# A change to a kernel

A Trainium2 kernel in Tile. Each change is traced through the code before it is run; then its result is given, and at the end why.

## The inputs

From the reference program:

~~~python
D_MODEL = 1024
BATCH = 1
SEQ = 256
DEPTH = 1
DEC_BATCH = 1
DEC_SEQ = 1024
PAST_LEN = 128
SG_HEADS = 4
SG_WIDTH = D_MODEL // 2
SG_HEAD_DIM = SG_WIDTH // SG_HEADS
SG_CHUNK = 128
GLA_HEADS = 4
GLA_K_WIDTH = D_MODEL // 4
GLA_V_WIDTH = D_MODEL // 2
GLA_DK = GLA_K_WIDTH // GLA_HEADS
GLA_DV = GLA_V_WIDTH // GLA_HEADS
GLA_CHUNK = 64
GLA_GATE_RANK = 16
GLA_GATE_NORMALIZER = 16.0
SPLIT_SIZES = (SG_WIDTH, SG_WIDTH, GLA_K_WIDTH, GLA_K_WIDTH, GLA_V_WIDTH, GLA_V_WIDTH, GLA_GATE_RANK, GLA_GATE_RANK)
SPLIT_IDX = tuple(int(i) for i in np.cumsum(SPLIT_SIZES)[:-1])
IN_COLS = int(sum(SPLIT_SIZES))
D_MIX = SG_WIDTH + GLA_V_WIDTH
D_FF = ((8 * D_MODEL // 3 + 127) // 128) * 128
CONV_WIDTH = 3
N_MOD = 6
EPS = 1e-6
kernel_name = "hymba_style_sg_gla_bidir_encoder"
_first_inputs = setup_inputs
_narrow_inputs = setup_inputs
~~~

The reference program's inputs, by name, type and shape:

~~~text
x_prompt: float32 [1, 256, 1024]
x_sample: float32 [1, 1024, 1024]
c_prompt: float32 [1, 1024]
c_sample: float32 [1, 1024]
w_ada: float32 [1, 1024, 6144]
b_ada: float32 [1, 6144]
g_pre_mix: float32 [1, 1024]
g_post_mix: float32 [1, 1024]
g_pre_ffn: float32 [1, 1024]
g_post_ffn: float32 [1, 1024]
w_in: float32 [1, 1024, 2592]
w_s: float32 [1, 4, 128, 128]
b_s: float32 [1, 4, 128]
g_vn: float32 [1, 512]
g_out_a: float32 [1, 512]
w_gf: float32 [1, 16, 256]
b_gf: float32 [1, 256]
w_gb: float32 [1, 16, 256]
b_gb: float32 [1, 256]
g_out_b: float32 [1, 512]
w_out: float32 [1, 1024, 1024]
w_up: float32 [1, 1024, 5632]
w_conv: float32 [1, 3, 5632]
b_conv: float32 [1, 5632]
w_down: float32 [1, 2816, 1024]
~~~

## The kernel

This version passes the check below. Parts that the changes do not touch are left out, as marked.

~~~python
from contextlib import ExitStack
import concourse.bass as bass
import concourse.tile as tile
from concourse import mybir
from concourse.masks import make_identity
from concourse._compat import with_exitstack
F32 = mybir.dt.float32
F32R = mybir.dt.float32r
BF16 = mybir.dt.bfloat16
U8 = mybir.dt.uint8
AF = mybir.ActivationFunctionType
ALU = mybir.AluOpType
PSUM = bass.MemoryType.PSUM
DRAM = bass.MemoryType.DRAM
P = 128
D = 1024
KT = 8
NTOK = 1280
NT = 10
NH = 4
CH = 64
DFF = 2816
NFF = DFF // P
EPS = 1e-6
QKL_BLOCKS = ((0, 256), (256, 512), (768, 512))
CFG = {"mix": 0, "s0": 2, "s3": 6, "s2": 11, "s1": 12, "mxl": 4, "pm": 8, "mt": 1, "ms": (2, 4, 6), "warm": 16, "h2": 7, "pmm": 4, "ml": 4, "mx8": 20}
@with_exitstack
def encoder_kernel(ctx: ExitStack, tc: tile.TileContext, x_prompt, x_sample, c_prompt, c_sample,
# ... lines 29 to 33 left out
    def pool(name, bufs=1, side="left", space=None):
        if space is None:
            cm = tc.tile_pool(name=name, bufs=bufs, side=side, reuse_waits="tile")
        else:
            cm = tc.tile_pool(name=name, bufs=bufs, space=space, reuse_waits="tile") if space == PSUM else tc.tile_pool(name=name, bufs=bufs, space=space)
        p = cm.__enter__()
        return p, lambda: cm.__exit__(None, None, None)
    def x_rows(t):
        return x_prompt[0, P * t:P * t + P, :] if t < 2 else x_sample[0, P * (t - 2):P * (t - 1), :]
    def out_rows(t):
        return out_p[0, P * t:P * t + P, :] if t < 2 else out_s[0, P * (t - 2):P * (t - 1), :]
    dram, dram_close = pool("scratch", space=DRAM)
    qk_d = [dram.tile([P, 2, NTOK], F32, name=f"qk_d{i}") for i in range(2)]
    vr_d = [dram.tile([NTOK, 512], F32, name=f"vr_d{i}") for i in range(2)]
    m_d = dram.tile([NTOK, D], F32, name="m_d")
    x1_d = dram.tile([NTOK, D], F32, name="x1_d")
    gate_d = [dram.tile([1, 2 * D], F32, name=f"gate_d{i}") for i in range(2)]
# ... lines 51 to 55 left out
    gpb, gpb_close = pool("gpb", bufs=3, space=PSUM)
# ... lines 57 to 59 left out
    def gtile(name, shape=(P, 512)):
        gstate.append(gstate.pop(0))
        return gstate[-1].tile(list(shape), F32, tag="g", name=name)
    def wslot(name):
        i = wstate["i"]
        wstate["i"] += 1
        if i % (5 + wstate["nx"]) < 5:
            return wp.tile([P, 2, 512], F32R, tag="w", name=name, bufs=5)
        return wstate["wx"].tile([P, 2, 512], F32R, tag="w", name=name, bufs=wstate["nx"])
    def raw_tile(name):
        return wp.tile([P, 512], F32, tag="raw", name=name, bufs=3)
    def split(w, raw, eng=None):
        nc.scalar.activation(w[:, 0, :], raw, AF.Copy)
        (eng or nc.gpsimd).tensor_tensor(out=w[:, 1, :], in0=raw, in1=w[:, 0, :].bitcast(F32), op=ALU.subtract)
    def rstd_of(pl, ssq, n, scale, eps, tag):
        ms = pl.tile([P, n], F32, tag="rm_" + tag, name="ms", bufs=2)
        nc.gpsimd.tensor_scalar(ms, ssq, scale, eps, op0=ALU.mult, op1=ALU.add)
        r = pl.tile([P, n], F32, tag="rr_" + tag, name="rstd", bufs=2)
        nc.gpsimd.tensor_tensor(out=r, in0=ms, in1=mhalf.to_broadcast([P, n]) if n > 1 else mhalf, op=ALU.pow)
        return r
    man = tc.manual_schedule(engines={mybir.EngineType.PE, mybir.EngineType.Activation, mybir.EngineType.DVE,
                                      mybir.EngineType.Pool})
    man.__enter__()
    nc.scalar.preload_act_table_set("natural_log_exp_and_others")
    ident = cp.tile([P, P], F32, name="ident")
    make_identity(nc, ident)
    mhalf = cp.tile([P, 1], F32, name="mhalf")
    nc.vector.memset(mhalf, -0.5)
    zcol = cp.tile([P, 16], F32, name="zcol")
    nc.vector.memset(zcol, 0.0)
    su, su_close = pool("startup", side="right")
    was = {0: su.tile([P, KT, 2, P], F32, tag="wa", name="wa0", bufs=3)}
    cin = su.tile([P, 256], F32, tag="mrow", name="cin", bufs=1)
    craw, csil = cin[0:16, 0:P], cin[0:16, P:2 * P]
    rows = [su.tile([P, P], F32, name=f"rows1_{i}") for i in range(2)]
    R1, r1n = {}, [0, 0]
    def put(eng, i, name, ap, n):
        eng.dma_start(rows[i][r1n[i]:r1n[i] + n, :], ap)
        R1[name] = r1n[i] + (56 if i else 0)
        r1n[i] += n
    r128 = lambda ap: ap.rearrange("(k p) -> k p", p=P)
    nc.scalar.dma_start(craw[0:8, :], c_prompt[0].rearrange("(k p) -> k p", p=P))
    nc.scalar.dma_start(craw[8:16, :], c_sample[0].rearrange("(k p) -> k p", p=P))
    put(nc.scalar, 0, "b_ada", r128(b_ada[0]), 48)
    put(nc.scalar, 0, "g_pre_mix", r128(g_pre_mix[0]), 8)
    def load_rows1b():
        put(nc.sync, 1, "g_pre_ffn", r128(g_pre_ffn[0]), 8)
        put(nc.sync, 1, "g_post_mix", r128(g_post_mix[0]), 8)
        put(nc.sync, 1, "g_post_ffn", r128(g_post_ffn[0]), 8)
        put(nc.sync, 1, "b_s", b_s[0], 4)
        put(nc.sync, 1, "g_out_a", r128(g_out_a[0]), 4)
        put(nc.sync, 1, "g_out_b", r128(g_out_b[0]), 4)
        o = r1n[1]
        R1["bg"] = 56 + o
        nc.sync.dma_start(rows[1][o:o + 4, 0:64], b_gf[0].rearrange("(h d) -> h d", d=64))
        nc.sync.dma_start(rows[1][o:o + 4, 64:128], b_gb[0].rearrange("(h d) -> h d", d=64))
    c1 = cp.tile([P, 96], F32, name="c1")
    def rows_tr(i):
        n = (56, 40)[i]
        pt = gtile(f"pt_r1_{i}")
        nc.tensor.transpose(pt[:, 0:n], rows[i][0:n, :], ident[0:n, 0:n])
        nc.vector.tensor_copy(c1[:, 56 * i:56 * i + n], pt[:, 0:n])
    cs = cp.tile([P, KT, 32], F32, name="cs")
    nc.vector.memset(cs, 0.0)
    def col(name, n):
        return c1[:, R1[name]:R1[name] + n]
    def bc2(ap, n):
        return ap.unsqueeze(2).to_broadcast([P, n, 2])
    def mod_finish(G, ps):
        mrow = raw_tile(f"mrow{G}")
        nc.scalar.activation(mrow, ps, AF.Copy)
        pt = gtile(f"pt_mod{G}", (P, 4, P))
        for j in range(4):
            nc.tensor.transpose(pt[:, j, :], mrow[:, P * j:P * j + P], ident)
        m = cp.tile([P, 16, 2], F32, name=f"modT{G}")
        nc.vector.tensor_tensor(
            out=m.rearrange("p (g j) s -> p g j s", g=4),
            in0=pt.rearrange("p j (g r) -> p g j r", g=4)[:, :, :, 0:2],
            in1=c1[:, R1["b_ada"] + 16 * G:R1["b_ada"] + 16 * G + 16].rearrange("p (g j) -> p g j", g=4)
            .unsqueeze(3).to_broadcast([P, 4, 4, 2]), op=ALU.add)
        return m
    xts = {}
    def load_x(t):
        xts[t] = su.tile([P, D], F32, tag="x", name=f"x{t}", bufs=4)
        nc.sync.dma_start(xts[t], x_rows(t))
    rx = {}
    def square_x(t):
        sq = su.tile([P, D], BF16, tag="sq", name=f"sq{t}", bufs=1)
        ssq = rx[t] = su.tile([P, 1], F32, tag="ssq", name=f"ssq{t}", bufs=3)
        nc.scalar.activation(sq, xts[t], AF.Square, accum_out=ssq)
    def norm_x(t):
        xt = xts[t]
        r = rstd_of(su, rx[t], 1, 1.0 / D, EPS, "x")
        nc.vector.tensor_scalar(xt, xt, r, None, op0=ALU.mult)
    def prep_x(t):
        square_x(t)
        norm_x(t)
    def transpose_x(t):
        xt = xts[t]
        for hf in range(2):
            pt = gtile(f"pt_x{t}_{hf}", (P, 4, P))
            for j in range(4):
                kt = 4 * hf + j
                nc.tensor.transpose(pt[:, j, :], xt[:, P * kt:P * kt + P], ident)
            c0 = P * t if t < 2 else P * ((t - 2) % 4)
            dst = xrs[t][:, 4 * hf:4 * hf + 4, c0:c0 + P]
            if hf:
                nc.scalar.activation(dst, pt, AF.Copy)
            else:
                nc.vector.tensor_copy(dst, pt)
    hh = h1p.tile([P, KT, NTOK], F32R, name="h1hi")
    hl = h1p.tile([P, KT, NTOK], F32R, name="h1lo")
    AB = cp.tile([P, KT, 2, 2], F32, name="AB")
    def prep_h1(t0, n, k0, k1):
        s = 0 if t0 == 0 else 1
        x = xrs[t0 // P]
        for kt in range(k0, k1):
            nc.vector.tensor_scalar(x[:, kt, 0:n], x[:, kt, 0:n], AB[:, kt, 1, s:s + 1], AB[:, kt, 0, s:s + 1],
                                    op0=ALU.mult, op1=ALU.add)
        hs = hh[:, k0:k1, t0:t0 + n]
        nc.scalar.activation(hs, x[:, k0:k1, 0:n], AF.Copy)
        nc.vector.tensor_tensor(out=hl[:, k0:k1, t0:t0 + n], in0=x[:, k0:k1, 0:n], in1=hs.bitcast(F32), op=ALU.subtract)
    def new_xr(t0):
        x = su.tile([P, KT, 512], F32, tag="xr", name=f"xr{t0}", bufs=1)
        xrs.update({t: x for t in range(t0, t0 + 4)})
    xrs = {t: x for x in [su.tile([P, KT, 256], F32, name="xr0")] for t in (0, 1)}
    new_xr(2)
    wqk, rqk = {}, {}
    rawl = su.tile([P, 256], F32, name="rawl").rearrange("p (k c) -> p k c", k=KT)
    def load_kt(kt):
        if kt:
            was[kt] = su.tile([P, KT, 2, P], F32, tag="wa", name=f"wa{kt}", bufs=3)
        for c in range(2):
            nc.sync.dma_start(was[kt][:, :, c, :],
                              w_ada[:, D * c + P * kt:D * c + P * kt + P].rearrange("(k p) c -> p k c", p=P))
        rqk[kt] = raw_tile(f"raw_qk{kt}")
        nc.sync.dma_start(rqk[kt], w_in[P * kt:P * kt + P, 1024:1536])
    def split_qk(kt):
        wqk[kt] = wslot(f"wqk{kt}")
        split(wqk[kt], rqk[kt])
    mrows = {}
    def mod_mm(kt):
        ps = gpa.tile([P, 512], F32, tag="g", name=f"ps_mod0_{kt}")
        for k in range(KT):
            g = k % 4
            nc.tensor.matmul(ps[32 * g:32 * g + 32, 0:256], cs[:, k, :], was[kt][:, k].rearrange("p a c -> p (a c)"),
                             start=(k < 4), stop=(k >= 4))
        mrow = mrows[kt] = su.tile([P, 256], F32, tag="mrow", name=f"mrow0_{kt}", bufs=1)
        nc.scalar.activation(mrow, ps[:, 0:256], AF.Copy)
    def mod_tr(kt):
        mrow = mrows[kt]
        pt = gpa.tile([P, 512], F32, tag="g", name=f"pt_mod0_{kt}")
        for c in range(2):
            nc.tensor.transpose(pt[:, P * c:P * c + P], mrow[:, P * c:P * c + P], ident)
        ab = AB[:, kt]
        nc.vector.tensor_reduce(out=ab, in_=pt[:, 0:256].rearrange("p (c g r) -> p c r g", c=2, g=4)[:, :, 0:2, :],
                                op=ALU.add, axis=mybir.AxisListType.X)
        bcol = c1[:, R1["b_ada"] + kt:R1["b_ada"] + kt + 9:8]
        nc.vector.tensor_tensor(out=ab, in0=ab, in1=bcol.unsqueeze(2).to_broadcast([P, 2, 2]), op=ALU.add)
        gcol = c1[:, R1["g_pre_mix"] + kt:R1["g_pre_mix"] + kt + 1]
        nc.vector.tensor_scalar(ab[:, 1, :], ab[:, 1, :], 1.0, gcol, op0=ALU.add, op1=ALU.mult)
    wl = [wslot(f"wl{kh}") for kh in range(2)]
    def split_l(kh):
        src = rawl[:, 4 * kh:4 * kh + 4, :].unsqueeze(2).to_broadcast([P, 4, 4, 32])
        v = lambda i: wl[kh][:, i, :].rearrange("p (k r c) -> p k r c", k=4, r=4)
        nc.gpsimd.tensor_copy(v(0), src)
        nc.gpsimd.tensor_tensor(out=v(1), in0=src, in1=v(0).bitcast(F32), op=ALU.subtract)
    for t in range(2, 6):
        load_x(t)
    load_kt(0)
    nc.sync.dma_start(rawl, w_in[:, 2560:2592].rearrange("(k p) c -> p k c", p=P))
    load_kt(1)
    load_rows1b()
    square_x(2)
    nc.scalar.activation(csil, craw, AF.Exp, scale=-1.0)
    square_x(3)
    nc.vector.tensor_scalar(csil, csil, 1.0, None, op0=ALU.add)
    nc.vector.reciprocal(csil, csil)
    nc.vector.tensor_tensor(out=csil, in0=csil, in1=craw, op=ALU.mult)
    norm_x(2)
    warm = gtile("warm")
    for i in range(CFG["warm"]):
        nc.tensor.matmul(warm[:, 0:P], ident, ident, start=True, stop=True)
    pt = gtile("pt_c")
    nc.tensor.transpose(pt[:, 0:16], csil, ident[0:16, 0:16])
    nc.vector.tensor_copy(cs[:, :, 0:2], pt[:, 0:16].rearrange("p (s k) -> p k s", s=2))
    norm_x(3)
    square_x(4)
    transpose_x(2)
    norm_x(4)
    square_x(5)
    transpose_x(3)
    norm_x(5)
    transpose_x(4)
    rows_tr(0)
    transpose_x(5)
    mod_mm(0)
    split_qk(0)
    mod_tr(0)
    prep_h1(256, 512, 0, 1)
    mod_mm(1)
    split_l(0)
    sg, sg_close = pool("sg")
    L = sg.tile([P, NTOK], F32R, name="L")
    def mm3(ps, pairs, mids):
        n = len(pairs)
        for i, (st, mv) in enumerate(pairs):
            for f in mids.get(i, ()):
                f()
            nc.tensor.matmul(ps, st, mv, start=(i == 0), stop=(i == n - 1))
    def qk_step(acc, kt):
        for t0, n, ct, ps in acc:
            if ct == 0:
                st = [wl[kt // 4][:, i, P * (kt % 4):P * (kt % 4) + P] for i in range(2)]
            else:
                st = [wqk[kt][:, i, P * (ct - 1):P * ct] for i in range(2)]
            for i, (w, h) in enumerate(((0, hh), (0, hl), (1, hh))):
                nc.tensor.matmul(ps, st[w], h[:, kt, t0:t0 + n], start=(kt == 0 and i == 0),
                                 stop=(kt == KT - 1 and i == 2), skip_group_check=True)
    def qk_done(acc):
        for t0, n, ct, ps in acc:
            if ct == 0:
                nc.scalar.activation(L[0:96, t0:t0 + n], ps[0:96], AF.Copy)
                nc.vector.tensor_tensor(out=L[32:64, t0:t0 + n], in0=ps[32:64],
                                        in1=L[32:64, t0:t0 + n].bitcast(F32), op=ALU.subtract)
            else:
                isq = ct < 3
                ev = sg.tile([P, 512], F32, tag="ev", name=f"ev{t0}_{ct}", bufs=2)
                nc.scalar.activation(ev[:, 0:n], ps, AF.Copy, scale=0.125 if isq else 1.0)
                nc.sync.dma_start(qk_d[(ct - 1) % 2][:, 0 if isq else 1, t0:t0 + n], ev[:, 0:n])
    def mtile(name):
        return mm.tile([P, 512], F32, tag="mm", name=name)
    acc = [(256, 512, ct, mtile(f"ps_qkS0_{ct}") if ct < 3 else gpb.tile([P, 512], F32, tag="g", name=f"ps_qkS0_{ct}"))
           for ct in range(5)]
    acc = acc[1:] + acc[:1]
    for kt in range(KT):
        if kt + 2 < KT:
            load_kt(kt + 2)
        qk_step(acc[:CFG["mt"]], kt)
        if kt + 1 < KT:
            mod_tr(kt + 1)
            prep_h1(256, 512, kt + 1, kt + 2)
            split_qk(kt + 1)
        qk_step(acc[CFG["mt"]:], kt)
        if kt in (1, 2):
            load_x(kt - 1)
        if 2 < kt < 7:
            load_x(kt + 3)
        if kt == 2:
            split_l(1)
        if kt in (3, 4):
            square_x(kt - 3)
        if kt in (4, 5):
            norm_x(kt - 4)
            transpose_x(kt - 4)
        if kt > 4:
            square_x(kt + 1)
        if kt > 5:
            prep_h1(0, 256, 4 * (kt - 6), 4 * (kt - 6) + 4)
            norm_x(kt)
        if kt + 2 < KT:
            mod_mm(kt + 2)
    new_xr(6)
    acc0 = acc
    acc = [(0, 256, ct, (mtile(f"ps_qkP_{ct}") if ct < 3 else gpb.tile([P, 512], F32, tag="g", name=f"ps_qkP_{ct}"))[:, 0:256])
           for ct in range(5)]
    acc = acc[3:4] + acc[:3] + acc[4:]
    qk_done(sorted(acc0, key=lambda a: a[2]))
    for kt in range(KT):
        qk_step(acc, kt)
        if kt == 0:
            rows_tr(1)
            square_x(9)
        if kt == 1:
            norm_x(8)
        if kt == 2:
            norm_x(9)
        if kt < 4:
            transpose_x(6 + kt)
        else:
            prep_h1(768, 512, 2 * (kt - 4), 2 * (kt - 4) + 2)
    qk_done(sorted(acc, key=lambda a: a[2]))
    su_close()
    sg2, sg2_close = pool("sg2")
    mo, mo_close = pool("mod", side="right")
    mods, mwa = {}, {}
    msteps = [(G, k) for G in (1, 2) for k in range(KT)]
    def mod_load(i):
        G, k = msteps[i]
        mwa[i] = mo.tile([P, 2048], F32, tag="wa", name=f"wa{G}_{k}", bufs=3)
        nc.sync.dma_start(mwa[i], w_ada[P * k:P * k + P, 2048 * G:2048 * G + 2048])
    def mod_step(i):
        G, k = msteps[i]
        if k == 0:
            mods[G] = mtile(f"ps_mod{G}")
        w = mwa.pop(i)
        for g in range(4):
            nc.tensor.matmul(mods[G][32 * g:32 * g + 32, :], cs[:, k, :], w[:, 512 * g:512 * g + 512],
                             start=(k == 0), stop=(k == KT - 1))
        if i + 3 < len(msteps):
            mod_load(i + 3)
        if k == KT - 1:
            mods[G] = mod_finish(G, mods[G])
    for i in range(3):
        mod_load(i)
    mi = 0
    acc = [(768, 512, ct, mtile(f"ps_qkS1_{ct}") if ct < 2 else gpb.tile([P, 512], F32, tag="g", name=f"ps_qkS1_{ct}"))
           for ct in range(5)]
    acc = acc[2:3] + acc[:2] + acc[3:]
    for kt in range(KT):
        qk_step(acc, kt)
        if kt in CFG["ms"]:
            mod_step(mi)
            mi += 1
    qk_done(sorted(acc, key=lambda a: a[2]))
    man.__exit__(None, None, None)
    wgr = raw_tile("wgr")[0:96, :].rearrange("p (h c) -> p h c", h=NH)
    wg = sg2.tile([96, NH, P], F32R, name="wg")
    nc.vector.memset(wgr, 0.0)
    for r in range(3):
        nc.scalar.dma_start(wgr[32 * r:32 * r + 16, :, 0:64], w_gf[0].rearrange("r (h d) -> r h d", d=64))
        nc.scalar.dma_start(wgr[32 * r + 16:32 * r + 32, :, 64:128], w_gb[0].rearrange("r (h d) -> r h d", d=64))
    nc.vector.tensor_copy(wg, wgr)
    nc.vector.tensor_tensor(out=wg[64:96], in0=wgr[64:96], in1=wg[64:96].bitcast(F32), op=ALU.subtract)
    gvn = sg2.tile([P, 512], F32, name="gvn")
    nc.sync.dma_start(gvn, g_vn.to_broadcast([P, 512]))
    wsr = raw_tile("wsr").rearrange("p (h c) -> p h c", h=NH)
    nc.sync.dma_start(wsr, w_s[0].rearrange("h i j -> i h j"))
    wsT = sg2.tile([P, NH, P], F32, name="wsT")
    pt = gtile("pt_ws", (P, NH, P))
    for h in range(NH):
        nc.tensor.transpose(pt[:, h, :], wsr[:, h, :], ident)
    nc.vector.tensor_copy(wsT, pt)
    def load_one(name, kt, ca, cb):
        raw = raw_tile(f"raw_{name}{kt}")
        nc.sync.dma_start(raw[:, 0:256], w_in[P * kt:P * kt + P, ca:ca + 256])
        nc.sync.dma_start(raw[:, 256:512], w_in[P * kt:P * kt + P, cb:cb + 256])
        w = wslot(f"w_{name}{kt}")
        split(w, raw, nc.vector if name == "a0" or kt % 2 else None)
        return w
    def group_mm(t, ws, name, mids):
        ps = mm.tile([P, 512], F32, tag="mm", name=f"ps_{name}{t}")
        ops = []
        for kt in range(KT):
            a, b = hh[:, kt, P * t:P * t + P], hl[:, kt, P * t:P * t + P]
            ops += [(a, ws[kt][:, 0, :]), (a, ws[kt][:, 1, :]), (b, ws[kt][:, 0, :])]
        mm3(ps, ops, mids)
        return ps
    def group_a(p, t, ws, mids):
        ps = group_mm(t, ws, f"ga{p}_", mids)
        vr = sg.tile([P, 512], F32, tag="ev", name=f"vr{p}_{t}", bufs=2)
        e = sg2.tile([P, 256], F32, tag="er", name=f"er{p}_{t}", bufs=2)
        nc.scalar.activation(e, ps[:, 256:512], AF.Exp, scale=-1.0)
        nc.scalar.activation(vr[:, 0:256], ps[:, 0:256], AF.Copy)
        nc.scalar.activation(e, e, AF.Ln, bias=1.0)
        nc.scalar.activation(e, e, AF.Exp, scale=-1.0)
        nc.vector.tensor_tensor(out=vr[:, 256:512], in0=ps[:, 256:512], in1=e, op=ALU.mult)
        nc.sync.dma_start(vr_d[p][P * t:P * t + P, :], vr)
    sgs = {}
    def group_b(p, t, ws, mids):
        ps = group_mm(t, ws, f"gb{p}_", mids)
        pv = ps.rearrange("p (a h c) -> p a h c", a=2, h=2)
        st = sg2.tile([P, 2, 6], F32, tag="bst", name="bst", bufs=2)
        mv = sg2.tile([P, 2, 2], F32, tag="mv", name="mv", bufs=2)
        for i in range(2):
            nc.vector.bn_stats(st[:, i, :], pv[:, 1, i, :])
        for i in range(2):
            nc.vector.bn_aggr(mv[:, i, :], st[:, i, :])
        ua = sg.tile([P, 2, 2, P], F32, tag="ev", name="ua", bufs=2)
        u = ua[:, 0]
        nc.scalar.activation(u, pv[:, 0], AF.Copy)
        r = rstd_of(sg2, mv[:, :, 1], 2, 1.0, EPS, "v")
        vn = sg2.tile([P, 2, P], F32, tag="er", name="vn", bufs=2)
        for i in range(2):
            nc.vector.tensor_scalar(vn[:, i, :], pv[:, 1, i, :], mv[:, i, 0:1], r[:, i:i + 1],
                                    op0=ALU.subtract, op1=ALU.mult)
        sgs[(p, t)] = (ua, vn)
    def sg_mix(p, t):
        ua, vn = sgs.pop((p, t))
        u, a = ua[:, 0], ua[:, 1]
        mx = gtile(f"mx{p}_{t}")
        for i in range(2):
            nc.tensor.matmul(mx[:, P * i:P * i + P], wsT[:, 2 * p + i, :], vn[:, i, :], start=True, stop=True)
        nc.vector.tensor_tensor(out=a, in0=mx[:, 0:256].rearrange("p (h c) -> p h c", h=2),
                                in1=gvn[:, 256 * p:256 * p + 256].rearrange("p (h c) -> p h c", h=2), op=ALU.mult)
        ssq = sg2.tile([P, 2], F32, tag="assq", name="assq", bufs=2)
        for i in range(2):
            bs = R1["b_s"] + 2 * p + i
            nc.vector.scalar_tensor_tensor(out=a[:, i, :], in0=a[:, i, :], scalar=c1[:, bs:bs + 1], in1=u[:, i, :],
                                           op0=ALU.add, op1=ALU.mult)
            nc.scalar.activation(vn[:, i, :], a[:, i, :], AF.Square, accum_out=ssq[:, i:i + 1])
        r = rstd_of(sg2, ssq, 2, 1.0 / P, EPS, "a")
        for i in range(2):
            nc.gpsimd.tensor_scalar(a[:, i, :], a[:, i, :], r[:, i:i + 1], 0.0, op0=ALU.mult, op1=ALU.add)
        nc.sync.dma_start(m_d[P * t:P * t + P, 256 * p:256 * p + 256], a.rearrange("p h c -> p (h c)"))
    ga = wo = pm = None
    RING = 6
    def gla_setup():
        nonlocal smask, mask, T, scT, St, bdqs, klp
        smask = ga.tile([P, 256], F32, name="smask")
        nc.vector.memset(smask, 1.0)
        sm3 = smask.rearrange("p (c t) -> p c t", t=CH)
        nc.vector.memset(sm3[0:64, :, 0:1], 0.0)
        nc.vector.memset(sm3[64:128, :, CH - 1:CH], 0.0)
        mf = ga.tile([P, P], F32, name="mf")
        nc.gpsimd.memset(mf, 1.0)
        for half in range(2):
            rows = mf[64 * half:64 * half + 64]
            nc.gpsimd.affine_select(out=rows[:, 0:64], in_=rows[:, 0:64], compare_op=ALU.is_ge, fill=0.0,
                                    base=0, pattern=[[1, 64]], channel_multiplier=-1)
            nc.gpsimd.affine_select(out=rows[:, 64:128], in_=rows[:, 64:128], compare_op=ALU.is_ge, fill=0.0,
                                    base=0, pattern=[[-1, 64]], channel_multiplier=1)
        mask = ga.tile([P, P], U8, name="mask")
        nc.vector.tensor_copy(mask, mf)
        T = ga.tile([P, 2, P], F32, name="T")
        nc.gpsimd.memset(T, 0.0)
        scT = [ga.tile([P, 2, P], F32, name=f"scT{i}") for i in range(RING)]
        St = ga.tile([P, 4 * RING, P], F32, name="St")
        bdqs = [ga.tile([P, 4, P], F32, name=f"bdq{i}") for i in range(2)]
        klp = ga.tile([P, 4, P], F32, name="klp")
        for z in scT + bdqs + [klp]:
            nc.gpsimd.memset(z, 0.0)
    smask = mask = T = scT = St = bdqs = klp = None
    hst, pst, qds = {}, {}, {}
    def s0(n):
        h, i = n // 5, (n % 5 + 1) % 5
        p, hr = h // 2, 64 * (h % 2)
        t0 = 256 * i
        if n % 5 == 0:
            hst[h] = ga.tile([P, 20], F32, tag="dec", name=f"dec{h}", bufs=2)
        dec = hst[h]
        qd = qds[n] = ga.tile([P, 256], F32, tag="qd", name=f"qd{h}_{i}", bufs=8)
        qk = ga.tile([P, 2, 256], F32, tag="qk", name=f"qk{h}_{i}", bufs=2)
        for d in range(2):
            nc.sync.dma_start(qk[64 * d:64 * d + 64], qk_d[p][hr:hr + 64, :, t0:t0 + 256])
        z = gtile(f"z{h}_{i}")
        z = z[:, 0:256]
        nc.tensor.matmul(z, wg[:, h, :], L[0:96, t0:t0 + 256], start=True, stop=True)
        bg = c1[:, R1["bg"] + h:R1["bg"] + h + 1]
        az = ga.tile([P, 256], F32, tag="az", name="az", bufs=1)
        nc.scalar.activation(az, z, AF.Abs, bias=bg)
        g = ga.tile([P, 256], F32, tag="gg", name="gg", bufs=1)
        nc.vector.tensor_scalar(g, z, bg, 0.0, op0=ALU.add, op1=ALU.min)
        nc.scalar.activation(az, az, AF.Exp, scale=-1.0)
        nc.scalar.activation(az, az, AF.Ln, bias=1.0)
        nc.gpsimd.tensor_tensor(out=g, in0=g, in1=az, op=ALU.subtract)
        b = ga.tile([P, 256], F32, tag="b", name="b", bufs=1)
        nc.vector.tensor_tensor_scan(b[0:64], smask[0:64], g[0:64], 0.0, op0=ALU.mult, op1=ALU.add)
        nc.vector.tensor_tensor_scan(b[64:128, ::-1], smask[64:128, ::-1], g[64:128, ::-1], 0.0,
                                     op0=ALU.mult, op1=ALU.add)
        b3 = b.rearrange("p (c t) -> p c t", t=CH)
        g3 = g.rearrange("p (c t) -> p c t", t=CH)
        bl = ga.tile([P, 4], F32, tag="bl", name="bl", bufs=2)
        for d in range(2):
            rs = slice(64 * d, 64 * d + 64)
            nc.vector.tensor_copy(bl[rs], b3[rs, :, CH - 1] if d == 0 else b3[rs, :, 0])
        kd = ga.tile([P, 256], F32, tag="kd", name="kd", bufs=2)
        nc.scalar.activation(kd, b, AF.Exp, scale=-1.0 / 16)
        eb = ga.tile([P, 256], F32, tag="az", name="eb", bufs=1)
        nc.scalar.activation(eb, b, AF.Exp, scale=1.0 / 16)
        nc.vector.tensor_tensor(out=g3, in0=bl.unsqueeze(2).to_broadcast([P, 4, CH]), in1=b3, op=ALU.subtract)
        nc.scalar.activation(dec[:, 4 * i:4 * i + 4], bl, AF.Exp, scale=1.0 / 16)
        nc.gpsimd.tensor_tensor(out=kd, in0=qk[:, 1, :], in1=kd, op=ALU.mult)
        nc.gpsimd.tensor_tensor(out=qd, in0=qk[:, 0, :], in1=eb, op=ALU.mult)
        kl = ga.tile([P, 256], F32, tag="kl", name="kl", bufs=2)
        nc.scalar.activation(kl, g, AF.Exp, scale=1.0 / 16)
        nc.gpsimd.tensor_tensor(out=kl, in0=qk[:, 1, :], in1=kl, op=ALU.mult)
        qd3 = qd.rearrange("p (c t) -> p c t", t=CH)
        bdq = bdqs[n % 2]
        for d in range(2):
            rs = slice(64 * d, 64 * d + 64)
            nc.scalar.activation(bdq[rs, :, 64 * d:64 * d + 64], qd3[rs], AF.Copy)
        pst[n] = (kd, kl)
    def s1(n):
        h, i = n // 5, (n % 5 + 1) % 5
        p = h // 2
        kd, kl = pst.pop(n)
        bdq = bdqs[n % 2]
        v = ga.tile([P, 2, P], F32, tag="v", name=f"v{h}_{i}", bufs=7)
        nc.sync.dma_start(v, vr_d[p][256 * i:256 * i + 256, P * (h % 2):P * (h % 2) + P]
                          .rearrange("(t p) c -> p t c", p=P))
        sk = gtile(f"sc{h}_{i}", (P, 4, P))
        sc, pk = sk[:, 0:2], sk[:, 2:4]
        for c in range(4):
            r0 = 64 * (c % 2)
            nc.tensor.matmul(sc[r0:r0 + 64, c // 2, :], kd[:, 64 * c:64 * c + 64], bdq[:, c, :], start=True, stop=True)
        for j in range(2):
            nc.tensor.transpose(pk[:, j, :], kl[:, P * j:P * j + P], ident)
        nc.vector.copy_predicated(T, mask.unsqueeze(1).to_broadcast([P, 2, P]), sc)
        for d in range(2):
# ... lines 550 to 557 left out
    def slot(n, j):
        return (4 * n + j) % (4 * RING)
    def s2(n):
        h, i = n // 5, (n % 5 + 1) % 5
# ... lines 562 to 566 left out
        with tc.high_priority():
# ... lines 568 to 572 left out
            if lo == 0 and n % RING == 0:
                nc.scalar.activation(St[64:128, slot(n, -1), :], ds[64:128, 0, :], AF.Copy)
                lo = 1
            nc.scalar.activation(St[64:128, slot(n, lo - 1):slot(n, 3), :], ds[64:128, lo:4, :], AF.Copy)
            for c in range(3 if i in (0, 4) else 4):
                nc.vector.scalar_tensor_tensor(out=St[0:64, slot(n, c + 1), :], in0=St[0:64, slot(n, c), :],
# ... lines 579 to 589 left out
    def s3(h, i):
# ... lines 591 to 593 left out
        sr = ga.tile([P, 2, P], F32, tag="sr", name=f"sr{h}_{i}", bufs=2)
# ... lines 595 to 597 left out
        ssq = ga.tile([P, 2], F32, tag="ossq", name="ossq", bufs=2)
        ob = ga.tile([P, 2, P], F32, tag="ob", name="ob", bufs=2)
# ... lines 600 to 615 left out
    def load_w(gi, kt):
        name, ca, cb = groups[gi]
        wts[(gi, kt)] = load_one(name, kt, ca, cb)
    wos = {}
    def load_wo(kt, n):
        gcol = col("g_out_a", 4)[:, kt:kt + 1] if kt < 4 else col("g_out_b", 4)[:, kt - 4:kt - 3]
        raw = raw_tile(f"raw_wo{kt}_{n}")
        nc.sync.dma_start(raw, w_out[P * kt:P * kt + P, 512 * n:512 * n + 512])
        if 2 * kt + n < 11:
            w = wo.tile([P, 2, 512], F32R, name=f"wo{kt}_{n}")
        else:
            w = wx.tile([P, 2, 512], F32R, tag="w", name=f"wo{kt}_{n}", bufs=5)
        nc.scalar.activation(w[:, 0, :], raw, AF.Copy, scale=gcol)
        nc.vector.scalar_tensor_tensor(out=w[:, 1, :], in0=raw, scalar=gcol, in1=w[:, 0, :].bitcast(F32),
                                       op0=ALU.mult, op1=ALU.subtract)
        wos[(kt, n)] = w
    mts, mloads, x1s = {}, {}, {}
    def load_m(t, pl):
        mts[t] = pl.tile([P, D], F32, tag="m", name=f"m{t}", bufs=1)
        mloads[t] = nc.sync.dma_start(mts[t], m_d[P * t:P * t + P, :])
    def transposed(src, name):
        pts = []
        for hf in range(2):
            pt = gtile(f"pt_{name}_{hf}", (P, 4, P))
            for j in range(4):
                kt = 4 * hf + j
                nc.tensor.transpose(pt[:, j, :], src[:, P * kt:P * kt + P], ident)
            pts.append(pt)
        return pts
    def prep_m(t, pl):
        m = mts[t]
        mh = pl.tile([P, KT, P], F32R, tag="mh", name=f"mh{t}", bufs=1)
        ml = pl.tile([P, KT, P], F32R, tag="ml", name=f"ml{t}", bufs=1)
        with tc.high_priority():
            for hf, pt in enumerate(transposed(m, f"m{t}")):
                ks = slice(4 * hf, 4 * hf + 4)
                nc.scalar.activation(mh[:, ks, :], pt, AF.Copy)
                nc.vector.tensor_tensor(out=ml[:, ks, :], in0=pt, in1=mh[:, ks, :].bitcast(F32), op=ALU.subtract)
        mts[t] = (mh, ml)
    def store_gates():
        gc = cp.tile([P, 4, KT], F32, name="gc")
        for i, (gate, gname) in enumerate(((mods[1][:, 0:8, :], "g_post_mix"), (mods[2][:, 8:16, :], "g_post_ffn"))):
            nc.vector.tensor_tensor(out=gc[:, 2 * i:2 * i + 2, :], in0=gate.rearrange("p k s -> p s k"),
                                    in1=col(gname, 8).unsqueeze(1).to_broadcast([P, 2, KT]), op=ALU.mult)
        pt = gtile("pt_gate")
        nc.tensor.transpose(pt[0:32, 0:P], gc.rearrange("p s k -> p (s k)"), ident)
        gr = raw_tile("gate_rows")[0:32, 0:P]
        nc.vector.tensor_copy(gr, pt[0:32, 0:P])
        for i in range(2):
            nc.sync.dma_start(gate_d[i].rearrange("o (r p) -> (o r) p", p=P), gr[16 * i:16 * i + 16, :])
    for kt in range(KT):
        load_w(0, kt)
    for g in range(4 * NT):
        gi, t = g // NT, g % NT
        mids = {}
        def at(i, fn):
            mids.setdefault(i, []).append(fn)
# ... lines 673 to 676 left out
        if 0 <= g - 8 < 20:
            at(CFG["s0"], lambda: s0(g - 8))
        if g > 21:
            at(CFG["mix"], lambda: sg_mix((g - 2) // NT - 2, (g - 2) % NT))
        for h in range(NH):
            for i in range(5):
                if g - 5 * h == 15 + (i - 1) % 5:
                    at(CFG["s3"], lambda h=h, i=i: s3(h, i))
        if 0 <= g - 10 < 20:
            at(CFG["s2"], lambda: s2(g - 10))
        if 0 <= g - 9 < 20:
            at(CFG["s1"], lambda: s1(g - 9))
        if g == 8:
            store_gates()
# ... lines 691 to 701 left out
        if g == 39:
            at(CFG["pm"], lambda: prep_m(0, pm))
            at(CFG["mx8"], lambda: sg_mix(1, NT - 2))
        ws = [wts[(gi, kt)] for kt in range(KT)]
        if gi < 2:
# ... lines 707 to 710 left out
        for _ in range(2):
# ... lines 712 to 719 left out
    def mix_mm(t, mids):
        mh, ml = mts.pop(t)
        ys = [mtile(f"y{t}_0"), gpb.tile([P, 512], F32, tag="g", name=f"y{t}_1")]
        for kt in range(KT):
            for n in range(2):
                nc.tensor.matmul(ys[n], mh[:, kt, :], wos[(kt, n)][:, 0, :], start=(kt == 0), stop=False)
                nc.tensor.matmul(ys[n], mh[:, kt, :], wos[(kt, n)][:, 1, :], start=False, stop=False)
            for n in range(2):
                nc.tensor.matmul(ys[n], ml[:, kt, :], wos[(kt, n)][:, 0, :], start=False, stop=(kt == KT - 1))
            for f in mids.get(kt, ()):
                f()
        return ys
    gstate[:] = [gpa, gpa, gpb]
    with tc.high_priority():
        ys0 = mix_mm(0, {CFG["mxl"]: [lambda: sg_mix(1, NT - 1)]})
    sg2_close()
    sg_close()
# ... lines 737 to 739 left out
    Gbc = tx.tile([P, 2, D], F32, name="G1")
    A2 = cp.tile([P, KT, 2], F32, name="A2")
# ... lines 742 to 744 left out
    HC = 644
    h2 = h2p.tile([P, 2, KT, HC], F32R, name="h2_0")
    halo = cp.tile([P, 2, KT, 1], F32R, name="halo")
    z16 = zcol.rearrange("p (a b) -> p a b", a=2).unsqueeze(3)
    for cc in (0, 257, 258):
        nc.scalar.activation(h2[:, :, :, cc:cc + 1], z16, AF.Copy)
    def mix_out(t, ys):
        s = 0 if t < 2 else 1
        xt = tx.tile([P, D], F32, tag="x", name=f"xb{t}", bufs=1)
        nc.sync.dma_start(xt, x_rows(t))
        x1 = tx.tile([P, D], F32, tag="x1", name=f"x1_{t}", bufs=2)
        ssq = tx.tile([P, 2], F32, tag="ssq", name="yssq", bufs=2)
        for n in range(2):
            nc.scalar.activation(x1[:, 512 * n:512 * n + 512], ys[n], AF.Square, accum_out=ssq[:, n:n + 1])
        s1_ = tx.tile([P, 1], F32, tag="s1", name="s1", bufs=2)
# ... lines 760 to 767 left out
        if t > 5:
            return
        s2_ = tx.tile([P, 1], F32, tag="s2", name="s2", bufs=2)
        nc.scalar.activation(xt, x1, AF.Square, accum_out=s2_)
# ... lines 772 to 774 left out
    def prep_h2(t, halves):
        s = 0 if t < 2 else 1
        for hf in range(2):
# ... lines 778 to 785 left out
            for tt, c0, n, j0 in h2_dst(t):
                dh, dl, src = h2[:, 0, ks, c0:c0 + n], h2[:, 1, ks, c0:c0 + n], pt[:, :, j0:j0 + n]
                nc.scalar.activation(dh, src, AF.Copy)
                nc.vector.tensor_tensor(out=dl, in0=src, in1=dh.bitcast(F32), op=ALU.subtract)
    blk_now = [0]
    def h2_dst(t):
        if blk_now[0] == 0:
            if t == 5:
                return [(t, 643, 1, 0)]
            return [(t, 1 + P * t if t < 2 else 259 + P * (t - 2), P, 0)]
        return [(t, 1 + P * (t - 5), P, 0)]
    load_m(1, tx)
    load_m(2, pm)
# ... lines 799 to 801 left out
    for t in range(1, NT):
        mids = {}
        if t + 1 < NT:
            mids[CFG["pmm"]] = [lambda: prep_m(t + 1, pm if t % 2 else tx)]
            if t + 2 < NT:
                mids[CFG["pmm"]].append(lambda: load_m(t + 2, tx if t % 2 else pm))
        if 2 <= t <= 7:
            mids[CFG["h2"]] = [lambda: prep_h2(t - 2, (x1s[t - 2][:, 0:512], x1s[t - 2][:, 512:1024]))] + mids.get(CFG["h2"], [])
        mix_out(t, mix_mm(t, mids))
    nc.scalar.activation(halo, h2[:, :, :, 642:643].bitcast(F32), AF.Copy)
    rows2 = tx.tile([P, 2, P], F32, name="rows2")
    nc.vector.memset(rows2, 0.0)
# ... lines 814 to 817 left out
    c2 = cp.tile([P, 4, 44], F32, name="c2")
# ... lines 819 to 833 left out
    Gbc2 = ff.tile([P, 2, D], F32, name="G2")
    nc.sync.dma_start(Gbc2.rearrange("p s c -> p (s c)"), gate_d[1].to_broadcast([P, 2 * D]))
    def fslot(name):
        return wp.tile([P, 2, 512], F32R, tag="w", name=name, bufs=5)
    for blk in range(2):
# ... lines 839 to 846 left out
        for f in range(NFF):
            accs = []
            for half in range(2):
                fi = f + NFF * half
                ps = fp.tile([P, 2, 512], F32, tag="f", name=f"up{blk}_{fi}")
                ws = []
                for kh in range(2):
# ... lines 854 to 859 left out
                    ws.append(w)
                outs = [ps[:, 0, 512 - bank[0]:512], ps[:, 1, 0:bank[1]]]
                cr = [slice(0, bank[0]), slice(bank[0], cols)]
                for kt in range(KT):
# ... lines 864 to 870 left out
                o0 = 512 - bank[0]
                u = ps.rearrange("p a b -> p (a b)")[:, o0:o0 + cols]
                acc = ff.tile([P, 642], F32, tag=f"acc{half}", name=f"acc{half}", bufs=1)
                cc = lambda i: c2[:, i, fi:fi + 1]
                nc.scalar.activation(acc[:, 0:nv], u[:, 1:1 + nv], AF.Identity, scale=cc(2), bias=cc(0))
                nc.vector.scalar_tensor_tensor(out=acc[:, 0:nv], in0=u[:, 0:nv], scalar=cc(1), in1=acc[:, 0:nv],
                                               op0=ALU.mult, op1=ALU.add)
                nc.vector.scalar_tensor_tensor(out=acc[:, 0:nv], in0=u[:, 2:2 + nv], scalar=cc(3), in1=acc[:, 0:nv],
                                               op0=ALU.mult, op1=ALU.add)
                accs.append(acc)
            ag, av = accs[0][:, 0:nv], accs[1][:, 0:nv]
            nc.scalar.activation(ag, ag, AF.Silu)
            nc.vector.tensor_tensor(out=av, in0=ag, in1=av, op=ALU.mult)
            gt = gg.tile([P, 2, 642], F32R, tag=f"g{f}", name=f"g{blk}_{f}", bufs=1)
            nc.scalar.activation(gt[:, 0, 0:nv], av, AF.Copy)
            nc.vector.tensor_tensor(out=gt[:, 1, 0:nv], in0=av, in1=gt[:, 0, 0:nv].bitcast(F32), op=ALU.subtract)
            gts.append(gt)
        if blk == 0:
            nc.scalar.activation(h2[:, :, :, 0:1], halo.bitcast(F32), AF.Copy)
            nc.scalar.activation(h2[:, :, :, 641:642], z16, AF.Copy)
            blk_now[0] = 1
        def next_h2(t):
            xh = [ff.tile([P, 642], F32, tag=f"acc{q}", name=f"xh{t}_{q}", bufs=1)[:, 0:512] for q in range(2)]
            sq2 = ff.tile([P, 2], F32, tag="sq2", name=f"sq2_{t}", bufs=1)
            jk = ff.tile([P, 512], BF16, tag="junk", name=f"junkh{t}", bufs=1)
# ... lines 896 to 898 left out
            s1_ = ff.tile([P, 1], F32, tag="s1", name="s1h", bufs=2)
            nc.gpsimd.tensor_tensor(out=s1_, in0=sq2[:, 0:1], in1=sq2[:, 1:2], op=ALU.add)
            r = rstd_of(ff, s1_, 1, 1.0 / D, EPS, "h")
            for q in range(2):
                nc.vector.tensor_scalar(xh[q], xh[q], r, None, op0=ALU.mult)
            return xh
        y0 = ff.tile([P, 5, 512], F32, tag="y0", name=f"y0_{blk}", bufs=1)
        ssq = ff.tile([P, 5, 2], F32, tag="ssq", name=f"fssq{blk}", bufs=1)
        junk = ff.tile([P, 512], BF16, tag="junk", name=f"junk{blk}", bufs=1)
        pend = None
        for n in range(2):
            pss = [fp.tile([P, 2, 512], F32, tag="f", name=f"dn{blk}_{n}_{i}") for i in range(3)]
            fin = blk == 1 and n == 1
            KS = 4 if fin else 3
            if fin:
                yv = [pss[0][:, 0, :], pss[0][:, 1, :], pss[1][:, 0, :], pss[2][:, 0, :],
                      gpa.tile([P, 512], F32, tag="g", name=f"dn{blk}_{n}_3")]
# ... lines 916 to 918 left out
            def load_dn(k):
                raw = raw_tile(f"raw_dn{blk}_{n}_{k}")
                nc.sync.dma_start(raw, w_down[P * k:P * k + P, 512 * n:512 * n + 512])
                w = fslot(f"wd{blk}_{n}_{k}")
                split(w, raw)
                return w
            def down(j, k, w):
                a, b = (gts[k][:, i, toff[j]:toff[j] + P] for i in range(2))
                nc.tensor.matmul(yv[j], a, w[:, 0, :], start=(k == 0), stop=False)
                nc.tensor.matmul(yv[j], a, w[:, 1, :], start=False, stop=False)
                nc.tensor.matmul(yv[j], b, w[:, 0, :], start=False, stop=(k == NFF - 1))
# ... lines 930 to 939 left out
            if n == 1:
                xo, y1 = [], []
                for j in range(5):
                    t = 5 * blk + j
                    xo.append(gg.tile([P, 1284], F32, tag=f"g{3 + j}", name=f"xo{t}", bufs=1))
                    nc.sync.dma_start(xo[j][:, 0:D], x1_d[P * t:P * t + P, :])
                    y1.append(gg.tile([P, 1284], F32, tag=f"g{8 + j}", name=f"y1_{t}", bufs=1))
            if n == 1:
                nc.gpsimd.tensor_scalar(ssq[:, :, 0], ssq[:, :, 0], 1.0 / D, EPS, op0=ALU.mult, op1=ALU.add)
            for js in sets:
# ... lines 950 to 953 left out
                for j in js:
# ... lines 955 to 957 left out
                    if n == 1:
                        r = rs[j] = ff.tile([P, 1], F32, tag="rf", name="rf", bufs=3)
# ... lines 960 to 969 left out
_INS = ["x_prompt", "x_sample", "c_prompt", "c_sample", "w_ada", "b_ada", "g_pre_mix", "g_post_mix", "g_pre_ffn",
        "g_post_ffn", "w_in", "w_s", "b_s", "g_vn", "g_out_a", "w_gf", "b_gf", "w_gb", "b_gb", "g_out_b", "w_out",
        "w_up", "w_conv", "b_conv", "w_down"]
_OUTS = [((1, 256, 1024), "float32"), ((1, 1024, 1024), "float32")]
def kernel(**inputs):
# ... lines 975 to 981 left out
    for name in _INS:
        a = _np.ascontiguousarray(inputs[name])
        arrays[f"in_{name}_dram"] = a
        args.append(nc.dram_tensor(f"in_{name}_dram", a.shape, _mybir.dt.from_np(a.dtype), kind="ExternalInput").ap())
    for i, (shape, dtype) in enumerate(_OUTS):
        dt = _mybir.dt.from_np(_np.dtype(dtype))
        args.append(nc.dram_tensor(f"out_{i}_dram", shape, dt, kind="ExternalOutput").ap())
    with _tile.TileContext(nc) as tc, tc.manual_schedule(engines={_mybir.EngineType.PE}):
        encoder_kernel(tc, *args)
    r = _run(nc, [arrays], core_ids=[0])
    return tuple(r.results[0][f"out_{i}_dram"] for i in range(len(_OUTS)))
~~~

## The check

Each version is built for the chip and then run in the instruction-level simulator with its race detector on. The run must end, and the outputs must be finite and agree with the reference within bounds. A version can fail by a data race, a semaphore race, a deadlock, NaN or inf, wrong values, a read of memory that it has not written, or a refusal by the build. The simulator fills memory that was never written with NaN and refuses most reads of bytes that still belong to an earlier tile. Tile gives a tile its slot at its first write; tiles of one tag take their slots in the order in which the code first writes them, while other ready work may be reordered; a deadlock over slots is found when the kernel is built.

## Change 1, to the kernel above

~~~diff
--- before.py
+++ after.py
@@ -276,17 +276,17 @@
             for i, (w, h) in enumerate(((0, hh), (0, hl), (1, hh))):
                 nc.tensor.matmul(ps, st[w], h[:, kt, t0:t0 + n], start=(kt == 0 and i == 0),
                                  stop=(kt == KT - 1 and i == 2), skip_group_check=True)
-    def qk_done(acc):
-        for t0, n, ct, ps in acc:
+    def qk_done(acc, ev):
+        for t0, n, ct, ps in sorted(acc, key=lambda a: a[2]):
             if ct == 0:
                 nc.scalar.activation(L[0:96, t0:t0 + n], ps[0:96], AF.Copy)
                 nc.vector.tensor_tensor(out=L[32:64, t0:t0 + n], in0=ps[32:64],
                                         in1=L[32:64, t0:t0 + n].bitcast(F32), op=ALU.subtract)
             else:
-                isq = ct < 3
-                ev = sg.tile([P, 512], F32, tag="ev", name=f"ev{t0}_{ct}", bufs=2)
-                nc.scalar.activation(ev[:, 0:n], ps, AF.Copy, scale=0.125 if isq else 1.0)
-                nc.sync.dma_start(qk_d[(ct - 1) % 2][:, 0 if isq else 1, t0:t0 + n], ev[:, 0:n])
+                i, a = (ct - 1) % 2, (ct - 1) // 2
+                nc.scalar.activation(ev[:, i, a, 0:n], ps, AF.Copy, scale=1.0 if a else 0.125)
+        for i in range(2):
+            nc.sync.dma_start(qk_d[i][:, :, t0:t0 + n], ev[:, i, :, 0:n])
     def mtile(name):
         return mm.tile([P, 512], F32, tag="mm", name=name)
     acc = [(256, 512, ct, mtile(f"ps_qkS0_{ct}") if ct < 3 else gpb.tile([P, 512], F32, tag="g", name=f"ps_qkS0_{ct}"))
@@ -296,6 +296,10 @@
         if kt + 2 < KT:
             load_kt(kt + 2)
         qk_step(acc[:CFG["mt"]], kt)
+        if kt in (4, 5):
+            norm_x(kt - 4)
+        if kt in (6, 7):
+            norm_x(kt)
         if kt + 1 < KT:
             mod_tr(kt + 1)
             prep_h1(256, 512, kt + 1, kt + 2)
@@ -307,16 +311,14 @@
             load_x(kt + 3)
         if kt == 2:
             split_l(1)
+        if kt in (4, 5):
+            transpose_x(kt - 4)
         if kt in (3, 4):
             square_x(kt - 3)
-        if kt in (4, 5):
-            norm_x(kt - 4)
-            transpose_x(kt - 4)
-        if kt > 4:
+        if kt == 6:
+            prep_h1(0, 256, 0, 4)
+        if kt in (5, 6):
             square_x(kt + 1)
-        if kt > 5:
-            prep_h1(0, 256, 4 * (kt - 6), 4 * (kt - 6) + 4)
-            norm_x(kt)
         if kt + 2 < KT:
             mod_mm(kt + 2)
     new_xr(6)
@@ -324,21 +326,23 @@
     acc = [(0, 256, ct, (mtile(f"ps_qkP_{ct}") if ct < 3 else gpb.tile([P, 512], F32, tag="g", name=f"ps_qkP_{ct}"))[:, 0:256])
            for ct in range(5)]
     acc = acc[3:4] + acc[:3] + acc[4:]
-    qk_done(sorted(acc0, key=lambda a: a[2]))
+    def ev_wa(name):
+        return su.tile([P, 2, 2, 512], F32, tag="wa", name=name, bufs=3)
+    qk_done(acc0, ev_wa("ev_S0"))
+    prep_h1(0, 256, 4, 8)
+    square_x(8)
     for kt in range(KT):
+        if kt < 2:
+            norm_x(8 + kt)
         qk_step(acc, kt)
         if kt == 0:
             rows_tr(1)
             square_x(9)
-        if kt == 1:
-            norm_x(8)
-        if kt == 2:
-            norm_x(9)
         if kt < 4:
             transpose_x(6 + kt)
         else:
             prep_h1(768, 512, 2 * (kt - 4), 2 * (kt - 4) + 2)
-    qk_done(sorted(acc, key=lambda a: a[2]))
+    qk_done(acc, ev_wa("ev_P"))
     su_close()
     sg2, sg2_close = pool("sg2")
     mo, mo_close = pool("mod", side="right")
@@ -371,7 +375,7 @@
         if kt in CFG["ms"]:
             mod_step(mi)
             mi += 1
-    qk_done(sorted(acc, key=lambda a: a[2]))
+    qk_done(acc, mo.tile([P, 2, 2, 512], F32, name="ev_S1"))
     man.__exit__(None, None, None)
     wgr = raw_tile("wgr")[0:96, :].rearrange("p (h c) -> p h c", h=NH)
     wg = sg2.tile([96, NH, P], F32R, name="wg")
~~~

### Trace

1. Diff in order.
 - `qk_done(acc, ev)`: sorts inside. Four ACT copies go to one `ev[:, i, a, 0:n]`, then two sync DMAs go to `qk_d[i][:, :, t0:t0+n]`. Tag "ev" of `sg` is no longer used here.
 - S0 loop: `norm_x(0)`, `norm_x(1)` at kt 4, 5 and `norm_x(6)`, `norm_x(7)` at kt 6, 7 move ahead of `mod_tr`. `transpose_x(kt-4)` now precedes `square_x(kt-3)`. `prep_h1(0,256,0,4)` stays at kt 6. `square_x(6)`, `square_x(7)` stay at kt 5, 6.
 - After the loop: `ev_wa` gives [P,2,2,512] F32 in `su`, tag "wa", bufs 3. `prep_h1(0,256,4,8)` and `square_x(8)` follow `qk_done`.
 - P loop: `norm_x(8)`, `norm_x(9)` move to the start of kt 0, 1. `qk_done` uses `ev_P`.
 - S1: `qk_done` uses a new `mo` tile `ev_S1`.

2. Index map of `qk_done`. Old: matrix `(ct-1)%2`, half 0 for ct 1, 2 with scale 0.125, half 1 for ct 3, 4 with scale 1.0. New: ct 1 gives (i,a)=(0,0), ct 2 (1,0), ct 3 (0,1), ct 4 (1,1), with scale `1.0 if a else 0.125`. The four cases match. After the loop `t0` and `n` hold the last tuple's values: (256,512), (0,256) and (768,512), the same for every tuple of its `acc`. The inner `i` is rebound by `for i in range(2)`, and `ps` is not used again.

3. Shapes and written bytes. The DMA source `ev[:, i, :, 0:n]` is [128,2,n] and the destination is [128,2,n] of [P,2,1280]. For P, n=256 and `ps` was already cut to 256 columns. The DMA reads only columns 0:256 of each half, all written by the copies. Partitions come from dim 0 on the SBUF side. ACT reads PSUM and writes fp32 SBUF, and the DMA touches no PSUM, so both operands are legal.

4. Can tag "wa" hold `ev`? A `was` tile has 8\*2\*128\*4 = 8192 bytes, and `ev` has 2\*2\*512\*4 = 8192 bytes, so the slot size does not grow. Tiles are wa0..wa7, then ev_S0, then ev_P. With three slots, ev_S0 follows wa5 and ev_P follows wa6. Their last readers are `mod_mm(5)` (issued at kt 3) and `mod_mm(6)` (kt 4). `mod_mm(7)` is at kt 5. All stand before `qk_done(acc0, ...)` on PE, so ACT waits only on earlier work. No later `load_kt` asks for a slot held by ev_S0: the last is `load_kt(7)` at kt 5.

5. Does each `norm_x` still follow its `square_x`?
 - kt 3: square 0. kt 4: norm 0, transpose 0, square 1. kt 5: norm 1, transpose 1, square 6. kt 6: norm 6, square 7. kt 7: norm 7.
 - After the loop: square 8. P kt 0: norm 8, then transpose 6 and square 9 after `qk_step`. kt 1: norm 9, transpose 7. kt 2, 3: transposes 8 and 9.
 - Every `rx[t]` exists and is written before it is read, and every transpose comes after its norm.

6. Tag "ssq", bufs 3. First writes run 2,3,4,5,0,1,6,7,8,9. Square 7 needs tile 0 free (norm 0, kt 4), square 8 needs tile 1 (norm 1, kt 5), and square 9 needs tile 6 (norm 6, kt 6). All are earlier in program order. The `rstd_of` tags have bufs 2, and each result is consumed by the DVE instruction of the same `norm_x`, so at most a short wait arises.

7. Tag "x", bufs 4. Loads run 2,3,4,5,0,1,6,7,8,9. x6 (kt 3) takes x4's slot, transposed before the loop. x8 (kt 5) takes x0's slot, transposed at kt 4. x9 (kt 6) takes x1's, transposed at kt 5. Could the earlier norms block DVE in a ring? `norm_x(6)` at kt 6 waits for Pool, then for `square_x(6)` on ACT at kt 5, then for x6's load, whose slot was freed long before. Nothing there depends on `mod_tr(7)`, which now queues behind it. `norm_x(0)` at kt 4 likewise depends on `square_x(0)` at kt 3. No cycle.

8. Late `prep_h1(0,256,4,8)`. It reads `xrs[0]`, which is xr0. `new_xr(6)` rebinds only t=6..9, so the name still points at xr0. `AB[:,4..7]` comes from `mod_tr(7)` at kt 6 at the latest. Its writes hh/hl[:,4:8,0:256] are first read by `qk_step(acc,4)`. Half 0..3 is written at kt 6, before P's kt 0. The S0 matmuls read columns 256:768 only, so they are disjoint. For xr6 in the single "xr" slot, the last reader of xr2 is `prep_h1(256,512,7,8)` at kt 6, before `transpose_x(6)`.

9. ACT, DVE and PE around the S0/P border. ACT: L copy, four ev copies, the prep copy, square 8. DVE: L subtract, prep scale, prep subtract, norm 8. The prep copy waits for DVE's scales, which wait only for the L subtract, and that waits for the L copy at ACT's head. Norm 8 waits for square 8, which waits for the x8 load. PE's P step starts with ct 3 and otherwise needs S0 accumulators released by the ACT copies and, for ct 0, DVE's L subtract, none of which waits for P's matmuls. The ring closes nowhere. The number of `mm` and `gpa` banks is in lines left out, but the order of PSUM first writes (mod_tr, transpose_x, mod_mm per trip) is unchanged.

10. ACT order inside kt 4: the transpose's `hf` copy now precedes `square_x(1)`. The copy needs PE transposes of x0, which need norm 0, whose square was at kt 3. `square_x(1)` is not needed by it. Tag "mrow", bufs 1: `mod_mm(kt+2)` still comes after `mod_tr(kt+1)`.

11. `su_close()` right after ev_P's DMAs. `mo` tiles may cover the bytes that the sync DMAs are still reading. The Trainium skill says two DMAs on one queue are not ordered by placement. The pools are opened with `reuse_waits="tile"`, and the DMAs are recorded accesses of ev_P, so the mod loads wait for their completion. `ev_S1` is its own tile in `mo` with no other writer. Its release waits for its two DMAs.

12. Space. `su` does not grow. `mo` goes from 3\*8192 = 24576 to 32768 bytes. `su` held about 24576+16384+16384+8192 = 65536 bytes plus small tiles, while `mo` plus `sg2` (about 9 KiB) stays near 41 KiB, so the early phase has room. Where `mo` closes relative to `ga` opening is in lines left out. By the printed tiles `ga` is near 60 KiB, beside about 80 KiB of h1, 46 KiB of weight slots and raws, and more, so overlap with the old `mo` would already have been too large.

13. Readers of `qk_d`. `s0` reads `qk_d[p][hr:hr+64, :, t0:t0+256]`. The region is the union of the three blocks (0:256, 256:768, 768:1280) in both halves, all written as before. The DRAM tile's tracked dependencies cover the two-half DMAs. Tag "ev" of `sg` is now first written by `vr` tiles, with its shape and bufs unchanged.

14. Weighing. No certain fault appears. The riskiest new access is ACT writing ev_S0 and ev_P into "wa" slots, then `mo` reusing those bytes. It closes with `mod_mm` of wa5/wa6 preceding in program order and with `reuse_waits="tile"` at the close. What remains is the space question around unseen pool lines. The forecast is a pass.

Verdict before the run: it passes the check (chance of passing: 89 in 100).

### Result

The version passed the check.

## Why change 1 passed

A near version deadlocked:

~~~text
DeadlockException: Deadlock detected!
Tile ev_S1_1066 (needed by I-1069, InstActivation from kernel.py::287) is waiting for a slot of tag 'wa' of pool 'mod' (bufs=3); all of that tag's slots are held by wa1_3_977, wa1_4_1013, wa1_5_1049.
Tile pt_ws_1092 (needed by I-1093, InstMatmult from kernel.py::395) is waiting for a slot of tag 'g' of pool 'gpb' (bufs=3); all of that tag's slots are held by ps_qkS1_2_924, ps_qkS1_3_925, ps_qkS1_4_926.
If the tiles on a line above must be live at the same time, raise bufs= for their tag or give some of them another tag.
  line 993, in kernel: with _tile.TileContext(nc) as tc, tc.manual_schedule(engines={_mybir.EngineType.PE}):
~~~

From that version to this one:

~~~diff
--- before.py
+++ after.py
@@ -376,5 +376,5 @@
             mod_step(mi)
             mi += 1
-    qk_done(acc, mo.tile([P, 2, 2, 512], F32, tag="wa", name="ev_S1", bufs=3))
+    qk_done(acc, mo.tile([P, 2, 2, 512], F32, name="ev_S1"))
     man.__exit__(None, None, None)
     wgr = raw_tile("wgr")[0:96, :].rearrange("p (h c) -> p h c", h=NH)
~~~

The place most likely to break is the `ev_S1` buffer. `qk_done` now needs one staging tile, and its ACT copies are what free the S1 accumulators of ct 1 to 4. In `mo.tile([P, 2, 2, 512], F32, name="ev_S1")` no tag is given, so the tile does not share tag "wa" and has a slot of its own.

The near version used `tag="wa"`, `bufs=3`. `CFG["ms"]` is (2, 4, 6), so S1 runs `mod_step` 0, 1 and 2. Each pops its own tile and calls `mod_load(i + 3)`, which leaves wa1_3, wa1_4 and wa1_5 in the three slots, exactly the holders in the message. Their matmuls are later `mod_step` calls, after the S1 loop. PE keeps its written order, and the `pt_ws` transposes stand first. `pt_ws` waits for a "g" slot of `gpb`, held by ps_qkS1_2 to ps_qkS1_4. Those are freed by the copies into `ev_S1`, which wait for a "wa" slot. The ring is closed.

The sharing rule for tags is Tile's; the holders come from the message. In `su` the same sharing is safe: ev_S0 and ev_P follow wa5 and wa6, whose readers `mod_mm(5)` and `mod_mm(6)` are issued at kt 3 and 4.

On a chip. No chip run of this version is shown, and a pass in the simulator leaves that open.

The trace in hindsight. The forecast was right. Step 4 decided the `su` side: it matched each staging tile with the "wa" tile it replaces and with that tile's last reader. For the `mo` side, step 11 only noted "`ev_S1` is its own tile in `mo` with no other writer". The protecting fact is that it has a slot of its own, but no step asked what the "wa" slots of `mo` held at that point, or followed the PE ring through `pt_ws` and `gpb`. So the real risk was passed over in half a sentence, and step 14 ranked another access above it. Steps 9 and 12 rested partly on left-out pool lines, and step 12 on an estimate of `ga`; the result settles that the build found room and no slot deadlock.

To carry over. When a change adds a staging tile whose copies free PSUM accumulators, list which tiles hold that tag's slots at its first write, prefetched ones included, and if all of that tag's slots are held, check that the readers of at least one of them stand earlier in the fixed PE order.
